# A change to a kernel

A Trainium2 kernel in Tile. Each change is traced through the code before it is run; then its result is given, and at the end why.

## The inputs

From the reference program:

~~~python
D_MODEL = 1024
BATCH = 1
SEQ = 1024
DEPTH = 2
EPS = 1e-6
MEM_LEN = 256
N_BRANCH = 4
A_WIDTH = 256
A_GROUPS = 4
A_GROUP_DIM = A_WIDTH // A_GROUPS
A_CHUNK = 128
B_HEADS = 8
B_NOPE = 64
B_ROPE = 32
B_QK_DIM = B_NOPE + B_ROPE
B_VDIM = 64
B_Q_RANK = 768
B_KV_RANK = 256
B_WIDTH = B_HEADS * B_VDIM
ATTN_BLOCK = 128
ROPE_THETA = 10000.0
C_WIDTH = 256
C_GROUP = 16
C_GROUPS = C_WIDTH // C_GROUP
C_STATE = 64
M_HEADS = 4
M_HEAD_DIM = 64
M_WIDTH = M_HEADS * M_HEAD_DIM
IN_SIZES = (A_WIDTH, A_WIDTH, A_WIDTH,
            B_Q_RANK, B_KV_RANK, B_ROPE, B_WIDTH,
            C_WIDTH, C_WIDTH,
            M_WIDTH, M_WIDTH,
            N_BRANCH * D_MODEL)
IN_WIDTH = sum(IN_SIZES)
kernel_name = "hybrid_gated_gmlp_mla_s5_memxattn"
~~~

The reference program's inputs, by name, type and shape:

~~~text
x: float32 [1, 1024, 1024]
mem: float32 [1, 256, 1024]
positions: int32 [1, 1024]
norm_g: float32 [2, 1024]
w_in: float32 [2, 1024, 7456]
b_merge: float32 [2, 4096]
a_norm_g: float32 [2, 256]
a_w_s: float32 [2, 4, 128, 128]
a_b_s: float32 [2, 4, 128]
b_q_norm_g: float32 [2, 768]
b_kv_norm_g: float32 [2, 256]
b_w_uq: float32 [2, 768, 768]
b_w_ukv: float32 [2, 256, 1024]
b_qk_g_q: float32 [2, 96]
b_qk_g_k: float32 [2, 96]
c_a_re: float32 [2, 16, 64]
c_a_im: float32 [2, 16, 64]
c_log_dt: float32 [2, 16]
c_b_re: float32 [2, 16, 64, 16]
c_b_im: float32 [2, 16, 64, 16]
c_c_re: float32 [2, 16, 16, 64]
c_c_im: float32 [2, 16, 16, 64]
c_d: float32 [2, 256]
c_w_glu: float32 [2, 256, 256]
c_b_glu: float32 [2, 256]
m_norm_g: float32 [2, 1024]
m_w_kv: float32 [2, 1024, 512]
m_qk_g_q: float32 [2, 64]
m_qk_g_k: float32 [2, 64]
w_br_a: float32 [2, 256, 1024]
w_br_b: float32 [2, 512, 1024]
w_br_c: float32 [2, 256, 1024]
w_br_m: float32 [2, 256, 1024]
w_out: float32 [2, 1024, 1024]
~~~

## The kernel

This version passes the check below. Parts that the changes do not touch are left out, as marked.

~~~python
import math
from contextlib import ExitStack
import concourse.bass as bass
import concourse.tile as tile
from concourse import mybir
from concourse.masks import make_identity
F32 = mybir.dt.float32
F32R = mybir.dt.float32r
BF16 = mybir.dt.bfloat16
I32 = mybir.dt.int32
AF = mybir.ActivationFunctionType
ALU = mybir.AluOpType
AX = mybir.AxisListType
MUL, ADD, SUB = ALU.mult, ALU.add, ALU.subtract
P = 128
D = 1024
S = 1024
EPS = 1e-6
NEG = -1.0e30
TWO_PI = 2.0 * math.pi
C1 = 6.28125
C2 = 1.9350051879882812e-3
C3 = TWO_PI - C1 - C2
MAGIC = 12582912.0
GELU_C = math.sqrt(2.0 / math.pi)
GELU_A = 0.044715
QK_SCALE = 96.0 ** -0.5
M_SCALE = 64.0 ** -0.5
B_CKV, B_CQ, B_CIN, B_BG, B_MG, B_CG, B_AU, B_AG, B_MQ, B_MRG = 0, 2, 8, 10, 14, 16, 18, 20, 22, 24
BR_KT = (2, 4, 2, 2)
BR_OFF = (0, 2, 6, 8)
CONSTS = (("norm_g", 8), ("b_merge", 32), ("gq_norm", 6), ("gkv_norm", 2), ("b_glu", 2), ("gm_norm", 8), ("gmq", 1), ("gmk", 1),
          ("b_s", 4), ("c_d", 16), ("c_a_re", 8), ("c_a_im", 8), ("c_log_dt", 8), ("gq_nope", 1), ("gk_nope", 1),
          ("gq_x1", 1), ("gq_x2", 1), ("gk_rope", 32))
class Trunk:
    def __init__(self, ctx, tc, a, out, depth):
        self.tc, self.nc, self.a, self.out, self.L = tc, tc.nc, a, out, depth
        mk = lambda **k: ctx.enter_context(tc.tile_pool(**k))
        self.cp = mk(name="cp", bufs=1)
        self.up = mk(name="up", bufs=NU)
        self.wp = mk(name="wp", bufs=2)
        self.bp = mk(name="bp", bufs=NBW)
# ... lines 43 to 45 left out
        self.pmm = mk(name="pmm", bufs=2, space=bass.MemoryType.PSUM)
# ... lines 47 to 49 left out
    def _n(self, base):
        self.nid += 1
        return f"{base}_{self.nid}"
    def U(self, base="u", dt=F32):
        n = self._n(base)
        UNAMES.add(n)
        return self.up.tile([P, 1024], dt, tag="u", name=n)
    def C(self, shape, base, dt=F32):
        n = self._n(base)
        return self.cp.tile(shape, dt, tag=n, name=n)
    def ss(self, n, base="s"):
        assert n <= 64
        t = self.sp.tile([P, 64], F32, tag="ss", name=self._n(base))
        return t[:, :n]
    def mm(self):
        return self.pmm.tile([P, 1024], F32, tag="mm", name=self._n("mm"))
    def tr(self):
        return self.ptr.tile([P, 512], F32, tag="tr", name=self._n("tr"))
    def pv(self):
        return self.ppv.tile([P, 512], F32, tag="pv", name=self._n("pv")) if self.ppv else self.tr()
    def psum(self, ctx, first):
        mk = lambda n, b: ctx.enter_context(self.tc.tile_pool(name=n, bufs=b, space=bass.MemoryType.PSUM))
        self.pbg = mk("pbg", 2 if first else 1)
        self.ppv = None if first else mk("ppv", 1)
    def tt(self, out, x, y, op, eng=None):
        (eng or self.nc.vector).tensor_tensor(out=out, in0=x, in1=y, op=op)
    def ts(self, out, x, s1, op0, s2=None, op1=None, eng=None):
        kw = {} if op1 is None else {"op1": op1}
        (eng or self.nc.vector).tensor_scalar(out=out, in0=x, scalar1=s1, scalar2=s2, op0=op0, **kw)
    def stt(self, out, x, s, y, op0, op1):
        self.nc.vector.scalar_tensor_tensor(out=out, in0=x, scalar=s, in1=y, op0=op0, op1=op1)
    def act(self, out, x, f, **k):
        self.nc.scalar.activation(out, x, f, **k)
    def split(self, hi, lo, src, gain=None, sub_eng=None):
        if gain is None:
            self.act(hi, src, AF.Copy)
            self.tt(lo, src, hi.bitcast(F32), SUB, eng=sub_eng)
        elif isinstance(gain, float):
            self.act(hi, src, AF.Copy, scale=gain)
            self.stt(lo, src, gain, hi.bitcast(F32), MUL, SUB)
        else:
            self.act(hi, src, AF.Identity, scale=gain)
            self.stt(lo, src, gain, hi.bitcast(F32), MUL, SUB)
    def rsqrt(self, x, n):
        y, h, t = self.ss(n, "ry"), self.ss(n, "rh"), self.ss(n, "rt")
        self.ts(y.bitcast(I32), x.bitcast(I32), 1, ALU.arith_shift_right)
        self.ts(y.bitcast(I32), y.bitcast(I32), -1, MUL, 0x5F3759DF, ADD)
        self.ts(h, x, -0.5, MUL)
        for _ in range(3):
            self.tt(t, y, y, MUL)
            self.tt(t, t, h, MUL)
            self.stt(y, t, 1.5, y, ADD, MUL)
        return y
    def sincos(self, sin, cos, x, n, tmp):
        k, r, b = tmp
        self.ts(k, x, 1.0 / TWO_PI, MUL, MAGIC, ADD)
        self.ts(k, k, MAGIC, SUB)
        self.stt(r, k, -C1, x, MUL, ADD)
        self.stt(r, k, -C2, r, MUL, ADD)
        self.stt(r, k, -C3, r, MUL, ADD)
        self.ts(r, r, math.pi, ALU.min, -math.pi, ALU.max)
        self.act(sin, r, AF.Sin)
        self.stt(b, r, -1.0, r, MUL, ALU.max)
        self.act(cos, b, AF.Sin, scale=-1.0, bias=self.half_pi)
    def wsplit(self, ap, n, gains=None, keep=False, bg=False, raw=None, eng=None):
        raw = (self.wraw(bg) if raw is None else raw)[:, :n]
        self.nc.sync.dma_start(out=raw, in_=ap)
        hi, lo = (self.U("wkh", F32R), self.U("wkl", F32R)) if keep else self.wpair(bg)
        if gains is None:
            self.nc.vector.tensor_copy(hi[:, :n], raw)
            self.tt(lo[:, :n], raw, hi[:, :n].bitcast(F32), SUB, eng=eng or self.nc.gpsimd)
        else:
            m = n // len(gains)
            for k, g in enumerate(gains):
                sl = slice(k * m, (k + 1) * m)
                self.split(hi[:, sl], lo[:, sl], raw[:, sl], gain=g)
        return hi, lo
    def wraw(self, bg=False):
        if bg:
            return self.bp.tile([P, 1024], F32, tag="br", bufs=1, name=self._n("br"))
        return self.wp.tile([P, 1024], F32, tag="wr", name=self._n("wr"))
    def wpair(self, bg=False):
        pool, x = (self.bp, "b") if bg else (self.wp, "w")
        return [pool.tile([P, 1024], F32R, tag=x + t, name=self._n(x + t)) for t in "hl"]
    def mmr(self, out, lhsT, rhs, start, stop):
        self.nc.tensor.matmul(out, lhsT, rhs, start=start, stop=stop)
    def block(self, w, xs, nkt):
        ps = self.mm()
        self.block_into(ps, w, 0, xs, nkt)
        return ps
    def block_into(self, ps, w, woff, xs, nkt, kts=None):
        hi, lo = w
        for kt in kts or range(nkt):
            sl = slice(woff + kt * P, woff + (kt + 1) * P)
            xh, xl = xs[kt]
            for j, (wa, xa) in enumerate(((hi, xh), (hi, xl), (lo, xh))):
                for h in range(2):
                    self.mmr(ps[:, h * 512:(h + 1) * 512], wa[:, sl], xa[:, h * 512:(h + 1) * 512],
                             kt == 0 and j == 0, kt == nkt - 1 and j == 2)
    def half_block(self, ps, w, xs, hs):
        hi, lo = w
        for kt in range(8):
            sl = slice(kt * P, (kt + 1) * P)
            xh, xl = xs[kt]
            self.mmr(ps, hi[:, sl], xh[:, hs], kt == 0, False)
            self.mmr(ps, hi[:, sl], xl[:, hs], False, False)
            self.mmr(ps, lo[:, sl], xh[:, hs], False, kt == 7)
    def cm(self, l, bi, xs):
        return self.block(self.wsplit(self.a["w_cm"][l, bi], 1024), xs, 8)
    def load_consts(self):
        a, L = self.a, self.L
        n = a["consts"].shape[1]
        pk = self.C([P, n], "consts")
        self.nc.sync.dma_start(out=pk, in_=a["consts"])
        at = 0
        for name, w in CONSTS:
            setattr(self, name, pk[:, at:at + w * L])
            at += w * L
        self.invf = pk[:, at:at + 16]
        self.invf_col = pk[:, at + 16:at + 17]
    def setup(self):
        nc, a, L = self.nc, self.a, self.L
        C = self.C
        self.ident = C([P, P], "ident")
        make_identity(nc, self.ident)
        self.identb = C([P, P], "identb", BF16)
        make_identity(nc, self.identb)
        self.ones = C([P, 1], "ones")
        nc.vector.memset(self.ones, 1.0)
        self.onesr = C([P, P], "onesr", F32R)
        nc.vector.tensor_copy(self.onesr, self.ones.to_broadcast([P, P]))
        self.zerob = C([P, P], "zerob", BF16)
        nc.gpsimd.memset(self.zerob, 0.0)
        self.maskb = C([P, P], "maskb", BF16)
        nc.gpsimd.memset(self.maskb, 0.0)
        nc.gpsimd.affine_select(out=self.maskb, in_=self.maskb, pattern=[[-1, P]], compare_op=ALU.is_ge,
                                fill=NEG, base=0, channel_multiplier=1)
        self.half_pi = C([P, 1], "hpi")
        nc.gpsimd.memset(self.half_pi, math.pi / 2)
        cols = self.U("cols")
        nc.gpsimd.memset(cols[:, 0:36], 0.0)
        self.sel2 = C([P, 2], "sel2")
        for sel, n, w in ((cols[:, 6:8], 2, 64), (cols[:, 16:24], 8, 16)):
            nc.gpsimd.memset(sel, 1.0)
            nc.gpsimd.affine_select(out=sel, in_=sel, pattern=[[-w, n]], compare_op=ALU.is_ge, fill=0.0,
                                    base=0, channel_multiplier=1)
            nc.gpsimd.affine_select(out=sel, in_=sel, pattern=[[w, n]], compare_op=ALU.is_ge, fill=0.0,
                                    base=w - 1, channel_multiplier=-1)
        nc.gpsimd.memset(cols[:, 34:35], 1.0)
        nc.vector.tensor_copy(self.sel2, cols[:, 6:8])
        self.selr = C([P, 36], "selr", F32R)
        nc.vector.tensor_copy(self.selr, cols[:, 0:36])
        self.cscr = self.dp.tile([256, 8, P], F32, name="cscr")
        self.yscr = self.dp.tile([256, 8, P], F32, name="yscr")
        self.gscr = self.dp.tile([2, P, S], F32, name="gscr")
        self.qscr = self.dp.tile([2, P, S], F32, name="qscr")
        self.xscr = self.dp.tile([8, P, S], F32, name="xscr")
        self.kscr = self.dp.tile([8, 96, S], F32, name="kscr")
        self.vscr = self.dp.tile([8, P, 8, 64], F32, name="vscr")
        self.q2scr = self.dp.tile([8, 96, S], F32, name="q2scr")
        self.rkscr = self.dp.tile([64, P], F32, name="rkscr")
        self.tabscr = self.dp.tile([2, P, S], F32, name="tabscr")
        self.ybscr = self.dp.tile([4, P, S], F32, name="ybscr")
        self.bgscr = self.dp.tile([len(BG), P, S], F32, name="bgscr")
        self.ysscr = self.dp.tile([8, P, S], F32, name="ysscr")
        self.riscr = self.dp.tile([6, 16, P], F32, name="riscr")
        self.ymscr = self.dp.tile([2, P, S], F32, name="ymscr")
    def setup_tables(self):
        nc, a, L = self.nc, self.a, self.L
        C = self.C
        shift = self.U("shift").rearrange("p (k j) -> p k j", k=8)
        nc.gpsimd.memset(shift, 0.0)
        idv = self.ident.rearrange("p (c s) -> p c s", c=16)
        for k in range(8):
            nc.vector.tensor_copy(shift[:, k].rearrange("p (c s) -> p c s", c=16)[:, :, 0:8 - k], idv[:, :, k:8])
        self.shscr = self.dp.tile([P, S], F32, name="shscr")
# ... lines 226 to 242 left out
        are, aim, ldt = self.c_a_re, self.c_a_im, self.c_log_dt
# ... lines 244 to 298 left out
    def make_xg(self, l, c, xt):
        hi, lo = self.U(f"xh{c}", F32R), self.U(f"xl{c}", F32R)
        self.split(hi, lo, xt, gain=self.norm_g[:, l * 8 + c:l * 8 + c + 1])
        if c == 0:
            self.xacc = self.wraw(True)
            self.xg = []
            if l == 0:
                self.tt(self.xacc, xt, xt, MUL, eng=self.nc.gpsimd)
            else:
                self.act(self.xacc, xt, AF.Square)
        else:
            sq = self.U("xsq")
            self.act(sq, xt, AF.Square)
            self.tt(self.xacc, self.xacc, sq, ADD, eng=self.nc.gpsimd)
        self.xg.append((hi, lo))
    def tok_sums(self, acc, nt=8):
        ps = self.pv()
        for t in range(nt):
            self.nc.tensor.matmul(ps[:, t:t + 1], acc[:, t * P:(t + 1) * P], self.ones, start=True, stop=True)
        return ps[:, :nt]
    def inv_rms(self, sums, n, width, pre=None):
        m = self.ss(n, "ms")
        if pre is None:
            self.ts(m, sums, 1.0 / width, MUL, EPS, ADD)
            return self.rsqrt(m, n)
        q = self.ss(n, "q")
        self.tt(q, pre, pre, MUL)
        self.tt(m, sums, q, MUL)
        self.ts(m, m, 1.0 / width, MUL, EPS, ADD)
        r = self.rsqrt(m, n)
        self.tt(r, r, pre, MUL)
        return r
    def keep(self, src, n, base):
        t = self.lp.tile([P, n], F32, tag=base, name=self._n(base))
        self.nc.vector.tensor_copy(t, src)
        return t
    def x_stats(self):
        self.rs = self.keep(self.inv_rms(self.tok_sums(self.xacc), 8, D), 8, "rs")
    def x_rows(self):
        hi, lo = self.U("dgh", F32R), self.U("dgl", F32R)
# ... lines 339 to 355 left out
    def s5_small(self, l):
# ... lines 357 to 370 left out
        up = [sd[:, i * 64:(i + 1) * 64].rearrange("p (a s) -> p a s", a=8) for i in range(4)]
        for s in range(8):
# ... lines 373 to 375 left out
            nc.vector.tensor_copy(up[3][:, :, s], self.powi[:, s + 1, o])
        nc.gpsimd.memset(sd[:, 256:768], 0.0)
        cbr, cbi = [sd[:, 256 + 256 * k:512 + 256 * k].rearrange("p (a c) -> p a c", a=8) for k in range(2)]
        for h in range(2):
# ... lines 380 to 383 left out
    def s5_tables(self, l, q):
        nc = self.nc
        bbr, bbi, Cr, Ci, up, cbr, cbi, gs = self.s5v
        pq = slice(4 * q, 4 * q + 4)
        g = nc.gpsimd
        hv = lambda z: (z[:, 0:512], z[:, 512:1024])
        v4 = lambda t: t.rearrange("p (a c s) -> p a s c", a=4, c=16)
        t0, t1 = hv(self.U("st"))
        def cprod(outr, outi, pr, pi, zr, zi, neg_i, eng):
            pr, pi = [x[:, pq].unsqueeze(3).to_broadcast([P, 4, 8, 16]) for x in (pr, pi)]
            zr, zi = [x[:, pq].unsqueeze(2).to_broadcast([P, 4, 8, 16]) for x in (zr, zi)]
            self.tt(v4(t0), pr, zr, MUL, eng=eng)
            self.tt(v4(t1), pi, zi, MUL, eng=eng)
            self.tt(outr, t0, t1, SUB, eng=eng)
            self.tt(v4(t0), pr, zi, MUL, eng=eng)
            self.tt(v4(t1), pi, zr, MUL, eng=eng)
            if neg_i:
                self.ts(t0, t0, -1.0, MUL, 0.0, ADD, eng=eng)
                self.tt(outi, t0, t1, SUB, eng=eng)
            else:
                self.tt(outi, t0, t1, ADD, eng=eng)
        Tr, Ti = hv(self.U("stt"))
        cprod(Tr, Ti, up[0], up[1], bbr, bbi, False, nc.vector)
# ... lines 407 to 409 left out
        for src, dst in ((Tr, wst[0]), (Ti, wst[1])):
            ps = self.tr()
            for k in range(4):
                nc.tensor.transpose(ps[:, k * P:(k + 1) * P], src[:, k * P:(k + 1) * P], self.ident)
            self.act(dst, ps, AF.Copy)
        ps = self.pv()
        for k in range(4):
            o_ = ps[:, k * 32:(k + 1) * 32]
            nc.tensor.matmul(o_, Tr[:, k * P:(k + 1) * P], cbr[:, 4 * q + k, :], start=True, stop=False)
            nc.tensor.matmul(o_, Ti[:, k * P:(k + 1) * P], cbi[:, 4 * q + k, :], start=False, stop=True)
        G = gs[:, q * 128:(q + 1) * 128]
        self.act(G, ps[:, 0:128], AF.Copy)
        mst, shift = self.U("mst"), self.U("shift")
        nc.sync.dma_start(out=shift, in_=self.shscr)
        for s4 in range(2):
            ps = self.tr()
            for j in range(4):
                sh = 7 - (4 * s4 + j)
                nc.tensor.matmul(ps[:, j * P:(j + 1) * P], shift[:, sh * P:(sh + 1) * P], G, start=True, stop=True)
            self.act(mst.rearrange("p (g c s) -> p s g c", g=8, c=16)[:, 4 * s4:4 * s4 + 4],
                     ps.rearrange("p (s g c) -> p s g c", s=4, g=8), AF.Copy)
# ... lines 431 to 438 left out
        while m < 128:
# ... lines 440 to 450 left out
            sib = si.unsqueeze(2).to_broadcast([P, 4, m])
            b0, b1 = [t[:, 0:4 * m].rearrange("p (a j) -> p a j", a=4) for t in (t0, t1)]
            self.tt(b0, x, srb, MUL, eng=g)
            self.tt(b1, y, sib, MUL, eng=g)
# ... lines 455 to 460 left out
    def s5_input(self, l):
        w = self.wcin if l == 0 else [self.wsplit(self.a["w_cm"][l, B_CIN + b], 1024) for b in range(2)]
        ps = [self.mm() for _ in range(2)]
        for kt in range(8):
            for b in range(2):
                self.block_into(ps[b], w[b], 0, self.xg, 8, (kt,))
        res = []
        for b in range(2):
            cr = self.U("cr")
            self.act(cr, ps[b], AF.Copy)
            res.append(cr)
        return res
    def s5_spread(self, cin):
        for b, cr in enumerate(cin):
            ct = self.U("ct")
            self.tt(ct.rearrange("p (s j) -> p j s", s=8), cr.rearrange("p (j s) -> p j s", s=8),
                    self.rsb.rearrange("p (j s) -> p j s", s=8), MUL)
            self.nc.sync.dma_start(out=self.cscr[b * P:(b + 1) * P].rearrange("c s j -> c (s j)"), in_=ct)
    def s5_scan(self, l, q, tabs):
# ... lines 480 to 487 left out
        for k in range(2):
            for p4 in range(4):
                for gh in range(2):
                    nc.tensor.matmul(ps[gh * 64:gh * 64 + 64, k * 512 + p4 * P:k * 512 + (p4 + 1) * P],
                                     wst[k][:, p4 * P + gh * 64:p4 * P + gh * 64 + 64],
                                     U8[:, 2 * p4 + gh, :], start=True, stop=True)
# ... lines 494 to 514 left out
        for q4 in range(2):
            ps = self.tr()
            for k in range(4):
# ... lines 518 to 520 left out
                o = ps[:, k * P:(k + 1) * P]
                nc.tensor.matmul(o, mst[:, g8 * P:(g8 + 1) * P], U8[:, g8, :], start=True, stop=False)
                nc.tensor.matmul(o[:, 1:P], cst[0][ph, p4 * P:(p4 + 1) * P], xr[ph, p4 * P:p4 * P + 127], start=False, stop=False)
                nc.tensor.matmul(o[:, 1:P], cst[1][ph, p4 * P:(p4 + 1) * P], xi[ph, p4 * P:p4 * P + 127], start=False, stop=True)
                self.stt(y[:, g8 * P:(g8 + 1) * P], U8[:, g8, :], self.c_d[:, l * 16 + g:l * 16 + g + 1], o, MUL, ADD)
        nc.sync.dma_start(out=self.yscr.rearrange("(g c) s j -> c s g j", c=16)[:, :, q * 8:q * 8 + 8, :], in_=y)
    def s5_glu(self, l):
        nc = self.nc
        yg, ys = [], []
        for b in range(2):
# ... lines 531 to 533 left out
            hi, lo = self.U("gch", F32R), self.U("gcl", F32R)
            self.split(hi, lo, y, gain=0.5)
            yg.append((hi, lo))
            ys.append(y)
# ... lines 538 to 545 left out
    def mem_kv(self, l):
# ... lines 547 to 549 left out
        for h in range(2):
            raw = self.U("mraw")
            nc.sync.dma_start(out=raw, in_=a["memT"][h])
            hi, lo = self.U("mh", F32R), self.U("ml", F32R)
            self.split(hi, lo, raw)
            sq = self.U("msq")
            self.act(sq, raw, AF.Square)
            rd = mrd[:, h * 256:(h + 1) * 256]
            nc.vector.reduce_sum(out=rd, in_=sq.rearrange("p (b m) -> p m b", b=4), axis=AX.X)
            mh.append(hi)
            ml.append(lo)
# ... lines 561 to 574 left out
        pv = ps.rearrange("p (t w) -> p t w", t=2)
        sq = self.U("ksq")
        sqv = sq[:, 0:512].rearrange("p (t w) -> p t w", t=2)
        self.act(sqv, pv[:, :, 0:256], AF.Square)
        ssk = self.ss(8, "ssk")
# ... lines 580 to 583 left out
        rk = self.inv_rms(ssk, 8, 64, pre)
        kn = sq[:, 512:1024].rearrange("p (t w) -> p t w", t=2)
        for t in range(2):
            self.tt(kn[:, t, :].rearrange("p (h d) -> p h d", h=4), pv[:, t, 0:256].rearrange("p (h d) -> p h d", h=4),
# ... lines 588 to 591 left out
        for t in range(2):
            self.split(mvk[:, t, 0], mvk[:, t, 1], pv[:, t, 256:512].rearrange("p (h d) -> p h d", h=4), gain=rsm[:, t:t + 1])
        pst = self.tr()
        for pr in range(2):
            for t in range(2):
                nc.tensor.transpose(pst[:, pr * 256 + t * P:pr * 256 + (t + 1) * P], kn[:, t, pr * P:(pr + 1) * P], self.ident)
        k2, kl = self.U("mk2", F32R), self.U("mkl", F32R)
        self.mk = k2, kl
# ... lines 600 to 607 left out
    def mq_stage(self, l):
        nc = self.nc
        ssm, sqs = self.ss(32, "ssm"), []
        for p in range(2):
            ps = self.cm(l, B_MQ + p, self.xg)
            sq = self.U("mqsq")
            self.act(sq, ps, AF.Square)
            q = self.U("mq")
            self.ts(q, ps, self.gmq[:, l:l + 1], MUL)
            nc.sync.dma_start(out=self.qscr[p], in_=q)
            sqs.append(sq)
        for p in range(2):
            nc.vector.tensor_copy(ssm.rearrange("p (t h) -> p t h", t=8)[:, :, 2 * p:2 * p + 2], self.head_sums(sqs[p], self.sel2, 2))
# ... lines 621 to 623 left out
        self.mqs = self.lp.tile([P, 32], F32, tag="mqs", name=self._n("mqs"))
        self.ts(self.mqs, r, M_SCALE, MUL)
    def krope(self, l):
# ... lines 627 to 646 left out
        for t in range(8):
            nc.tensor.transpose(pt[:, t * 64:(t + 1) * 64], kc[0:64, t * P:(t + 1) * P], self.ident[0:64, 0:64])
        v = [kr[:, i * 256:(i + 1) * 256] for i in range(4)]
        krv, k2, m1, m2 = [x.rearrange("p (t f) -> p t f", t=8) for x in v]
# ... lines 651 to 654 left out
        self.sspe = self.lp.tile([P, 8], F32, tag="sspe", name=self._n("sspe"))
        nc.vector.reduce_sum(out=self.sspe, in_=k2, axis=AX.X)
        self.krot = self.lp.tile([P, 8, 32], F32, tag="krot", name=self._n("krot"))
        cg, sg = self.rope_key_tables(l)
        self.tt(m1, krv, cg, MUL)
        self.tt(m2, krv, sg, MUL)
        self.tt(self.krot[:, :, 0:16], m1[:, :, 0:16], m2[:, :, 16:32], SUB)
        self.tt(self.krot[:, :, 16:32], m1[:, :, 16:32], m2[:, :, 0:16], ADD)
    def rope_key_tables(self, l):
        rt = self.U("rt")[:, 0:512].rearrange("p (n t a f) -> p n t a f", n=2, t=8, a=2)
        g = self.gk_rope[:, l * 32:(l + 1) * 32]
        res = []
        for k, tab in enumerate((self.cos, self.sin)):
            for h in range(2):
                self.tt(rt[:, k, :, h, :], tab.rearrange("p (t f) -> p t f", t=8),
                        g[:, h * 16:h * 16 + 16].unsqueeze(1).to_broadcast([P, 8, 16]), MUL)
            res.append(rt[:, k].rearrange("p t a f -> p t (a f)"))
        return res
    def rope_query_setup(self):
        nc = self.nc
        c, s = self.U("ropec"), self.U("ropes")
        pos, x = self.U("pos", I32), self.U("ang")
        nc.sync.dma_start(out=pos, in_=self.a["pos_b"])
        nc.vector.tensor_copy(x, pos)
        self.ts(x, x, self.invf_col, MUL)
        self.sincos(s, c, x, S, [self.U("rk"), self.U("rr"), self.U("rb")])
        for k, t in enumerate((c, s)):
            nc.sync.dma_start(out=self.tabscr[k], in_=t)
    def rope_query_tables(self):
        res = []
        for k in range(2):
            t = self.U("ropet")
            self.nc.sync.dma_start(out=t, in_=self.tabscr[k])
            res.append(t)
        return res
    def latents(self, l, first, n, base, gain, between=()):
        res = []
        for b in range(n):
            ps = self.cm(l, first + b, self.xg)
            if b < len(between):
                for f in between[b]:
                    f()
                self.mark(f"{base}{l}")
            hi, lo = self.U(f"{base}h{b}", F32R), self.U(f"{base}l{b}", F32R)
            if b == 0:
                acc = self.U(base + "acc")
                self.act(acc, ps, AF.Square)
            else:
                sq = self.U(base + "sq")
                self.act(sq, ps, AF.Square)
                self.tt(acc, acc, sq, ADD, eng=self.nc.gpsimd)
            self.split(hi, lo, ps, gain=gain[:, l * n + b:l * n + b + 1])
            res.append((hi, lo))
        return res, acc
    def head_sums(self, sq, sel, n):
        ps = self.pv()
        for t in range(8):
            self.nc.tensor.matmul(ps[:, t * n:(t + 1) * n], sq[:, t * P:(t + 1) * P], sel, start=True, stop=True)
        return ps[:, 0:8 * n].rearrange("p (t h) -> p t h", t=8)
    def q_stage(self, l, qacc):
        nc = self.nc
        c, s = self.rope_query_tables()
        w = lambda b: self.wsplit(self.a["b_w_uq"][l, b], 768)
        g = [t[:, l:l + 1] for t in (self.gq_x1, self.gq_x2)]
        dst = self.q2scr
        ps1 = self.block(w(0), self.cq, 6)
        ps2 = self.block(w(1), self.cq, 6)
        o1, t1, o2, t2 = [self.U("qr") for _ in range(4)]
        self.stt(o1, ps1, g[0], c, MUL, MUL)
        self.stt(t2, ps1, g[0], s, MUL, MUL)
        self.stt(t1, ps2, g[1], s, MUL, MUL)
        self.stt(o2, ps2, g[1], c, MUL, MUL)
        self.tt(o1, o1, t1, SUB, eng=nc.gpsimd)
        self.tt(o2, o2, t2, ADD, eng=nc.gpsimd)
        sq1, sq2 = self.U("qsq"), self.U("qsq")
        self.act(sq1, ps1, AF.Square)
        self.act(sq2, ps2, AF.Square)
        self.tt(sq1, sq1, sq2, ADD)
        for x, o in enumerate((o1, o2)):
            nc.sync.dma_start(out=dst[:, 64 + 16 * x:80 + 16 * x], in_=o)
        rows = [self.tr() for _ in range(2)]
        def sums(sq, at, first=False, last=False):
            hi, lo = self.U("sqh", F32R), self.U("sql", F32R)
            self.split(hi, lo, sq, sub_eng=nc.gpsimd)
            for k, part in enumerate((hi, lo)):
                for h in range(2):
                    self.mmr(rows[h][0:10], self.selr[:, at:at + 10], part[:, h * 512:(h + 1) * 512], first and k == 0, last and k == 1)
        sums(qacc, 26, first=True)
        sqs = [(sq1, 16)]
        for p in range(4):
            ps = self.block(w(2 + p), self.cq, 6)
            sq = self.U("qsq")
            self.act(sq, ps, AF.Square)
            q = self.U("q")
            self.ts(q, ps, self.gqk[:, l:l + 1], MUL)
            nc.sync.dma_start(out=dst[2 * p:2 * p + 2, 0:64], in_=q)
            sums(*sqs[p])
            sqs.append((sq, 6 - 2 * p))
        sums(*sqs[4], last=True)
        row = self.U("row")
        for h in range(2):
            self.act(row[0:10, h * 512:(h + 1) * 512], rows[h][0:10], AF.Copy)
        pt = self.mm()
        for t in range(8):
            nc.tensor.transpose(pt[:, t * 10:(t + 1) * 10], row[0:10, t * P:(t + 1) * P], self.ident[0:10, 0:10])
        pv = pt[:, 0:80].rearrange("p (t m) -> p m t", t=8)
        alq = self.inv_rms(pv[:, 8], 8, 768, self.rs)
        pre, ssq = self.ss(64, "pre"), self.ss(64, "ssq")
        v3 = lambda x: x.rearrange("p (h t) -> p h t", h=8)
        nc.vector.tensor_copy(v3(pre), alq.unsqueeze(1).to_broadcast([P, 8, 8]))
        nc.vector.tensor_copy(v3(ssq), pv[:, 0:8])
        r = self.inv_rms(ssq, 64, 96, pre)
        qs = self.lp.tile([P, 64], F32, tag="qs", name=self._n("qs"))
        self.ts(qs, r, QK_SCALE, MUL)
        self.qs = [qs[:, 16 * p:16 * p + 16] for p in range(4)]
    def v_stage(self, l):
        nc = self.nc
        wh, wl = self.wsplit(self.a["b_w_v"][l], 1024)
        for t in range(8):
            ps = self.tr()
            xsl = slice(t * P, (t + 1) * P)
            for kt in range(2):
                wsl = slice(kt * 512, (kt + 1) * 512)
                xh, xl = self.ckv[kt]
                self.mmr(ps, xh[:, xsl], wh[:, wsl], kt == 0, False)
                self.mmr(ps, xl[:, xsl], wh[:, wsl], False, False)
                self.mmr(ps, xh[:, xsl], wl[:, wsl], False, kt == 1)
            vt = self.U("vt")
            self.ts(vt[:, 0:512], ps, self.bkv[:, t:t + 1], MUL)
            nc.sync.dma_start(out=self.vscr[:, :, t, :].rearrange("h p d -> p h d"), in_=vt[:, 0:512].rearrange("p (h d) -> p h d", h=8))
    def k_stage(self, l, between):
        nc = self.nc
        w = self.wsplit(self.a["b_w_k"][l], 1024)
        kraw, sqs = [], []
        ssk = self.lp.tile([P, 64], F32, tag="ss64", name=self._n("ssk"))
        def sums(p):
            nc.vector.tensor_copy(ssk[:, p * 16:(p + 1) * 16].rearrange("p (h t) -> p t h", h=2),
                                  self.head_sums(sqs[p], self.sel2, 2))
        for p in range(4):
            ps = self.mm()
            self.block_into(ps, w, p * 256, self.ckv, 2)
            sq = self.U("ksq")
            self.act(sq, ps, AF.Square)
            sqs.append(sq)
            kr = self.U("kraw")
            self.act(kr, ps, AF.Copy)
            kraw.append(kr)
            if p:
                sums(p - 1)
        between()
        sums(3)
        v3 = lambda x: x.rearrange("p (h t) -> p h t", h=8)
        b8 = self.bkv.unsqueeze(1).to_broadcast([P, 8, 8])
        bb = self.ss(64, "bb")
        self.tt(v3(bb), b8, b8, MUL)
        self.tt(ssk, ssk, bb, MUL)
        self.tt(v3(ssk), v3(ssk), self.sspe.unsqueeze(1).to_broadcast([P, 8, 8]), ADD)
# ... lines 812 to 815 left out
        pt = self.tr()
        nc.tensor.transpose(pt[0:64, 0:P], fk, self.ident)
        fr = self.U("fkr")[0:64, 0:P]
        nc.vector.tensor_copy(fr, pt[0:64, 0:P])
# ... lines 820 to 826 left out
        for x in range(2):
            kro = self.U("kro")
            self.tt(kro.rearrange("p (t h f) -> p t h f", t=8, h=8),
                    self.krot[:, :, x * 16:x * 16 + 16].unsqueeze(2).to_broadcast([P, 8, 8, 16]),
                    rk.rearrange("p (h t) -> p t h", h=8).unsqueeze(3).to_broadcast([P, 8, 8, 16]), MUL, eng=nc.gpsimd)
            kt = self.U("krt")
            for tg in range(2):
                pt = self.tr()
                for j in range(4):
                    t = 4 * tg + j
                    nc.tensor.transpose(pt[:, j * P:(j + 1) * P], kro[:, t * P:(t + 1) * P], self.ident)
                self.act(kt[:, tg * 512:(tg + 1) * 512], pt, AF.Copy)
            nc.sync.dma_start(out=self.kscr[:, 64 + 16 * x:80 + 16 * x], in_=kt)
        for p in range(4):
            self.tt(kraw[p], kraw[p], rbs[p], MUL)
            nc.sync.dma_start(out=self.kscr[2 * p:2 * p + 2, 0:64], in_=kraw[p])
    def fetch(self, src, pair=None, raw=None, sub_eng=None):
        n = src.shape[0]
        raw = self.wraw() if raw is None else raw
        self.nc.sync.dma_start(out=raw[0:n], in_=src)
        hi, lo = pair or (self.U("fh", F32R), self.U("fl", F32R))
        self.split(hi[0:n], lo[0:n], raw[0:n], sub_eng=sub_eng or self.nc.gpsimd)
        return hi, lo
    def load_head(self, h):
        k = self.fetch(self.kscr[h])
        raw, v = self.wraw(), self.U("v", F32R)
        raw = raw[:, 0:512]
        self.nc.sync.dma_start(out=raw, in_=self.vscr[h].rearrange("p t d -> p (t d)"))
        vv = v.rearrange("p (t k d) -> p k t d", t=8, k=2)
        self.split(vv[:, 0], vv[:, 1], raw.rearrange("p (t d) -> p t d", t=8), sub_eng=self.nc.gpsimd)
        return k, v
    def load_q(self, h):
        return self.fetch(self.q2scr[h], self.wpair())
# ... lines 860 to 883 left out
    def attn_probs(self, scores):
        pts = []
        for ps, n, nm, sc, sm in scores:
            pr = self.U("pr")
            self.act(pr[:, 0:n], ps[:, 0:n], AF.Exp, bias=nm, scale=sc, accum_out=sm)
            pts.append(pr)
        return pts
    def sum_rows(self, sums, dst):
        nc = self.nc
        ri = self.ss(16, "ri")
        nc.vector.reciprocal(out=ri, in_=sums)
        pt = self.tr()
        nc.tensor.transpose(pt[0:16, 0:P], ri, self.ident)
        rows = self.U("rows")
        nc.vector.tensor_copy(rows[0:16, 0:P], pt[0:16, 0:P])
        nc.sync.dma_start(out=dst, in_=rows[0:16, 0:P])
    def attn_values(self, hh, b, pts, v, y, mid):
# ... lines 901 to 904 left out
        def turn(s2):
            pt = self.tr()
            for sj in range(2):
                st = 2 * s2 + sj
                for j in range(2):
# ... lines 910 to 912 left out
                    else:
                        nc.tensor.transpose(d, pts[j][:, st * P:(st + 1) * P], self.ident)
            pu = self.U("pT", F32R)
            self.split(pu[:, 0:512], pu[:, 512:1024], pt)
            return pu
        def add(s2, pu):
            for sj in range(2):
                st = 2 * s2 + sj
                vs = v[:, st * P:(st + 1) * P]
                ph, pl = pu[:, sj * 256:sj * 256 + 256], pu[:, 512 + sj * 256:512 + sj * 256 + 256]
                self.mmr(o, vs, ph, st == 0, False)
                self.mmr(o, vs, pl, False, st == 2 * b + 1)
# ... lines 925 to 935 left out
    def fold(self, y, o, hh):
        a, b = slice(hh * 64, hh * 64 + 64), slice(64 - hh * 64, 128 - hh * 64)
        for i in range(0, y.shape[1], 256):
            tmp = self.yp.tile([P, 256], F32, tag="yt", name=self._n("yt"))
            self.act(tmp[a], o[b, i:i + 256], AF.Copy)
            self.tt(y[a, i:i + 256], o[a, i:i + 256], tmp[a], ADD)
    def mem_q(self, head):
        nc = self.nc
        raw, q = self.wraw(), self.U("mq", F32R)
        hs = slice(head % 2 * 64, head % 2 * 64 + 64)
        nc.sync.dma_start(out=raw, in_=self.qscr[head // 2, hs].unsqueeze(0).to_broadcast([2, 64, S]))
        self.act(q, raw, AF.Copy)
        self.tt(q[64:128], raw[64:128], q[64:128].bitcast(F32), SUB)
        return q
# ... lines 950 to 964 left out
    def mem_probs(self, scores, sm):
        ps, nm, sc = scores
        pr = self.U("mpr")
        for j in range(4):
            self.act(pr[:, j * 256:(j + 1) * 256], ps[:, j * 256:(j + 1) * 256], AF.Exp,
                     bias=nm[:, j:j + 1], scale=sc[:, j:j + 1], accum_out=sm[:, j:j + 1])
        return pr
    def mem_values(self, head, c, pr, y):
        nc = self.nc
        pus = []
        for mt in range(2):
            pt = self.tr()
            for j in range(4):
                nc.tensor.transpose(pt[:, j * P:(j + 1) * P], pr[:, j * 256 + mt * P:j * 256 + (mt + 1) * P], self.ident)
            pu = self.U("pT", F32R)
            self.split(pu[:, 0:512], pu[:, 512:1024], pt)
            pus.append(pu)
        o = self.pv()
# ... lines 983 to 987 left out
    def mem_attention(self, l):
        steps = [(h, c) for h in range(4) for c in range(2)]
        qts = {}
        msum = self.lp.tile([P, 64], F32, tag="ss64", name=self._n("msum"))
        sums = [msum[:, 16 * p:16 * p + 16] for p in range(2)]
        def front(i):
            h, c = steps[i]
            at = h % 2 * 8 + 4 * c
            return self.mem_probs(self.mem_scores(h, c, qts[h]), sums[h // 2][:, at:at + 4])
        self.mark(f"mem{l}")
        qts[0] = self.mem_q(0)
        pr = front(0)
        for i, (h, c) in enumerate(steps):
            self.mark(f"mem{l}")
            if c == 0 and h < 3:
                qts[h + 1] = self.mem_q(h + 1)
            nxt = front(i + 1) if i + 1 < len(steps) else None
            if h % 2 == 0 and c == 0:
                y = self.U("ym")
            self.mem_values(h, c, pr, y)
            if h % 2 == 1 and c == 1:
                self.nc.sync.dma_start(out=self.ymscr[h // 2], in_=y)
                self.sum_rows(sums[h // 2], self.riscr[4 + h // 2])
            pr = nxt
            yield
    def attention(self, l):
        steps = [(h, b) for h in range(8) for b in range(4)]
        kv, qts, ys = {}, {}, {}
        sums = self.lp.tile([P, 64], F32, tag="ss64", name=self._n("asum"))
        def load(i):
            if i >= len(steps):
                return
            h, b = steps[i]
            if b == 0:
                qts[h] = self.load_q(h)
                kv[h] = self.load_head(h)
        def scores(i):
            h, b = steps[i]
            self.asum = sums[:, h // 2 * 16:h // 2 * 16 + 16]
            self.mark(f"scores{l}")
            return self.attn_scores(h, b, qts[h], kv[h][0])
# ... lines 1029 to 1031 left out
        for i, (h, b) in enumerate(steps):
# ... lines 1033 to 1037 left out
            def mid():
                if nxt is not None:
                    self.mark(f"probs{l}")
                    box.append(self.attn_probs(nxt))
                    self.mark(f"values{l}")
            self.mark(f"values{l}")
            self.attn_values(h % 2, b, pr, kv[h][1], ys[h], mid)
            if h % 2 == 1 and b == 3:
                self.nc.sync.dma_start(out=self.ybscr[h // 2], in_=ys[h])
                self.sum_rows(sums[:, h // 2 * 16:h // 2 * 16 + 16], self.riscr[h // 2])
                self.bg_gate(l, 1, h // 2)
            pr = box[0] if box else None
    def cmn(self, l, bi):
        t = self.U("cmn")
        self.tt(t, self.cm(l, bi, self.xg), self.rsb, MUL)
        return t
    def background(self, l, bi, bias=None, y=None, ri=None, dst=None):
        nc = self.nc
        ft = lambda n, dt=F32: self.fp.tile([P, S], dt, tag="ft", name=self._n(n))
        low = lambda: self.tc.high_priority(offset=-LOW)
        with self.tc.high_priority(offset=-1000):
            hi, lo = self.wsplit(self.a["w_cm"][l, bi], 1024, bg=True)
        x = ft("bgx")
        for h in range(2):
            hs = slice(h * 512, (h + 1) * 512)
            with low():
                ps = self.pbg.tile([P, 512], F32, tag="bg", name=self._n("bg"))
                self.half_block(ps, (hi, lo), self.xg, hs)
            self.tt(x[:, hs], ps, self.rsb[:, hs], MUL)
        with low():
            if y is None:
                self.act(x, x, AF.Tanh, scale=0.5, bias=bias)
# ... lines 1070 to 1084 left out
            nc.sync.dma_start(out=dst, in_=x)
    def bg_gate(self, l, br, b):
        bi = {1: B_BG, 2: B_CG, 3: B_MG}[br] + b
        y = {1: self.ybscr, 2: self.gscr, 3: self.ymscr}[br][b]
        self.mark(f"bgnd{l}")
        ri = {1: 0, 2: 0, 3: 4}[br] + b
        self.background(l, bi, y=y, ri=self.riscr[ri], dst=self.ysscr[BR_OFF[br] - 2 + b])
    def bg_merge(self, l, i, c):
        at = l * 32 + 8 * i + c
        self.mark(f"bgnd{l}")
        self.background(l, B_MRG + 8 * i + c, bias=self.bm_half[:, at:at + 1], dst=self.bgscr[BG.index((i, c))])
    def gated(self, br, own):
        ys = []
        for b in range(BR_KT[br]):
            pair = None
            if b < min(own, 2):
                pair = self.wpair(True)
            elif b < own:
                pair = [self.fp.tile([P, S], F32R, tag="ft", name=self._n("ys")) if 2 * b + k < 7 else self.U("ys", F32R)
                        for k in range(2)]
            ys.append(self.fetch(self.ysscr[BR_OFF[br] - 2 + b], pair, self.wraw(True), self.nc.vector))
        return ys
    def silu2(self, l, bi):
        x = self.cmn(l, bi)
        sg = self.U("sg")
        self.act(sg, x, AF.Tanh, scale=0.5)
        self.stt(sg, sg, 1.0, x, ADD, MUL)
        return sg
    def gelu2(self, out, x, tmp):
        self.act(tmp, x, AF.Square)
        self.ts(tmp, tmp, GELU_A, MUL, 1.0, ADD)
        self.tt(tmp, tmp, x, MUL)
        self.act(tmp, tmp, AF.Tanh, scale=GELU_C)
        self.stt(out, tmp, 1.0, x, ADD, MUL)
    def branch_a(self, l):
# ... lines 1120 to 1125 left out
        for tg in range(2):
# ... lines 1127 to 1150 left out
            for gg in range(2):
                dh = vh[gg].rearrange("p (g n c) -> p g n c", g=2, n=8)[:, :, 4 * tg:4 * tg + 4, :]
                dl = vl[gg].rearrange("p (g n c) -> p g n c", g=2, n=8)[:, :, 4 * tg:4 * tg + 4, :]
                for g2 in range(2):
                    self.act(dh[:, g2], vv[:, 2 * gg + g2], AF.Copy)
                    self.tt(dl[:, g2], vv[:, 2 * gg + g2], dh[:, g2].bitcast(F32), SUB, eng=nc.gpsimd)
        ws = self.U("ws")
        nc.sync.dma_start(out=ws[:, 0:512], in_=self.a["a_w_s"][l])
        wv = ws[:, 0:512].rearrange("p (g t) -> p g t", g=4)
        nc.gpsimd.affine_select(out=wv, in_=wv, pattern=[[0, 4], [1, P]], compare_op=ALU.is_ge, fill=0.0,
                                base=0, channel_multiplier=-1)
        wsr = self.U("wsr", F32R)
        self.split(wsr[:, 0:512], wsr[:, 512:1024], ws[:, 0:512], sub_eng=nc.gpsimd)
        ug = []
        for b in range(2):
            u, tmp = self.cmn(l, B_AU + b), self.U("aut")
            self.gelu2(u, u, tmp)
            sg = self.silu2(l, B_AG + b)
            self.tt(u, u, sg, MUL, eng=nc.gpsimd)
            ug.append(u)
        ya = []
        for b in range(2):
# ... lines 1173 to 1184 left out
            for h in range(2):
                pt = self.tr()
                for j in range(4):
                    n = 4 * h + j
                    nc.tensor.transpose(pt[:, j * P:(j + 1) * P], sA[:, n * P:(n + 1) * P], self.ident)
                self.stt(ug[b][:, h * 512:(h + 1) * 512], pt, 0.25, ug[b][:, h * 512:(h + 1) * 512], MUL, MUL)
            hi, lo = self.U("yah", F32R), self.U("yal", F32R)
            self.split(hi, lo, ug[b])
            ya.append((hi, lo))
        return ya
    def merge(self, l, i, ys, first=False, last=False, ahead=None):
# ... lines 1196 to 1203 left out
        def weights(c):
            off = (BR_OFF[i] * 8 + c * kt) * P
            return self.wsplit(self.a["w_br"][l][:, off:off + 1024], 1024, keep=True, raw=self.wraw(last),
                               eng=nc.vector if first and c == 0 else None)
        nxt = weights(0)
        for c in range(8):
# ... lines 1210 to 1227 left out
            else:
                self.stt(g, g, 1.0, psy, ADD, MUL)
                self.tt(self.mg[c], self.mg[c], g, ADD, eng=None if last else nc.gpsimd)
            if last:
                hi, lo = self.U(f"mh{c}", F32R), self.U(f"ml{c}", F32R)
                self.split(hi, lo, self.mg[c], gain=0.5)
                self.mgs.append((hi, lo))
        return res
    def mark(self, n):
        MARKS.append((self.nid + 1, n))
    def run(self):
        nc, a = self.nc, self.a
        warm = self.ss(1, "warm")
        nc.vector.memset(warm, 0.0)
        self.act(warm, warm, AF.Tanh)
        self.load_consts()
        self.mark("xg")
        self.wcin = [self.wsplit(a["w_cm"][0, B_CIN], 1024, eng=nc.vector)]
        xs = [self.U("x") for _ in range(8)]
        for c in range(8):
            nc.sync.dma_start(out=xs[c], in_=a["xT"][c])
            if c == 0:
                self.wcin.append(self.wsplit(a["w_cm"][0, B_CIN + 1], 1024))
        for c in range(8):
            self.make_xg(0, c, xs[c])
        self.mark("setup")
        self.setup()
        for l in range(self.L):
            part = ExitStack()
            self.psum(part, True)
            src = a["xT"] if l == 0 else self.xscr
            dst = self.out if l == self.L - 1 else self.xscr
            self.mark(f"s5in{l}")
            cin = self.s5_input(l)
            self.mark(f"xstats{l}")
            self.x_stats()
            if l == 0:
                self.mark("setup")
                self.setup_tables()
            self.mark(f"ckv{l}")
            self.ckv, kacc = self.latents(l, B_CKV, 2, "kv", self.gkv_norm, ((self.x_rows, lambda: self.s5_spread(cin)),))
            for i, c in BG[:NB1]:
                self.bg_merge(l, i, c)
            self.mark(f"s5tab{l}")
            self.s5_small(l)
            st = {0: self.s5_tables(l, 0)}
            self.mark(f"mq{l}")
            self.krope(l)
            self.mq_stage(l)
            self.bkv = self.keep(self.inv_rms(self.tok_sums(kacc), 8, 256, self.rs), 8, "bkv")
            def scan(q):
                self.mark(f"s5scan{l}")
                self.s5_scan(l, q, st[q])
            def glu():
                self.mark(f"glu{l}")
                self.s5_glu(l)
            scan(0)
            self.mark(f"s5tab{l}")
            st[1] = self.s5_tables(l, 1)
            self.mark(f"k{l}")
            self.k_stage(l, lambda: self.v_stage(l))
            scan(1)
            self.mark(f"memkv{l}")
            self.mem_kv(l)
            glu()
            if l == 0:
                self.mark("setup")
                self.rope_query_setup()
            for b in range(2):
                self.bg_gate(l, 2, b)
            for _ in self.mem_attention(l):
                pass
            for b in range(2):
                self.bg_gate(l, 3, b)
            for i, c in BG[NB1:NB2]:
                self.bg_merge(l, i, c)
            self.mark(f"cq{l}")
            self.cq, qacc = self.latents(l, B_CQ, 6, "cq", self.gq_norm)
            self.mark(f"qproj{l}")
            self.q_stage(l, qacc)
            part.close()
            part = ExitStack()
            self.psum(part, False)
            for i, c in BG[NB2:]:
                self.bg_merge(l, i, c)
            self.attention(l)
            self.mark(f"brA{l}")
            ysa = self.branch_a(l)
            self.mark(f"mergeA{l}")
            ys = self.merge(l, 0, ysa, first=True, ahead=(AH[0], lambda: self.gated(2, 2)))
            self.mark(f"mergeC{l}")
            ys = self.merge(l, 2, ys, ahead=(AH[1], lambda: self.gated(3, 0)))
            self.mark(f"mergeM{l}")
            ys = self.merge(l, 3, ys, ahead=(AH[2], lambda: self.gated(1, 4)))
            self.mark(f"mergeB{l}")
            self.merge(l, 1, ys, last=True)
            self.mark(f"out{l}")
            for c in range(8):
                xr = self.U("xres")
                nc.sync.dma_start(out=xr, in_=src[c])
                w = self.wsplit(a["w_out"][l, c], 1024)
                if l == self.L - 1 and c == 7:
                    for h in range(2):
                        hs = slice(h * 512, (h + 1) * 512)
                        ps = self.tr()
                        self.half_block(ps, w, self.mgs, hs)
                        self.tt(xr[:, hs], xr[:, hs], ps, ADD)
                        nc.sync.dma_start(out=dst[c][:, hs], in_=xr[:, hs])
                    continue
                ps = self.block(w, self.mgs, 8)
                self.tt(xr, xr, ps, ADD)
                nc.sync.dma_start(out=dst[c], in_=xr)
                if l < self.L - 1:
                    self.make_xg(l + 1, c, xr)
            part.close()
NU = 35
AH = (6, 4, 3)
NBW = 2
LOW = 100000
BG = [(1, c) for c in range(8)] + [(3, c) for c in range(6, 8)]
NB1 = 9
NB2 = 10
MARKS = []
UNAMES = set()
def trunk_kernel(tc, a, out, depth=2):
    with ExitStack() as ctx:
        t = Trunk(ctx, tc, a, out, depth)
        t.lp = ctx.enter_context(tc.tile_pool(name="lp", bufs=1))
        t.run()
def _layout(i):
    import numpy as np
    f = {k: np.asarray(v) for k, v in i.items()}
    L = f["w_in"].shape[0]
    A = np.ascontiguousarray
    r = {}
    r["xT"] = A(f["x"][0].T.reshape(8, P, S))
    m = f["mem"][0].T.reshape(2, 4, P, 256)
    r["memT"] = A(m.transpose(0, 2, 1, 3).reshape(2, P, 1024))
    r["positions"] = A(f["positions"][0].reshape(8, P).T)
    half = 16
    freq = np.float32(10000.0) ** (-np.arange(half, dtype=np.float32) / np.float32(half))
    r["inv_freq"] = np.concatenate([np.broadcast_to(freq, (P, half)), np.tile(freq, 8)[:, None]], axis=1)
    r["pos_b"] = A(np.broadcast_to(f["positions"], (P, S)))
    def pcol(v, n):
        return A(v.reshape(L, n, P).transpose(2, 0, 1).reshape(P, L * n))
    r["norm_g"] = pcol(f["norm_g"], 8)
# ... lines 1374 to 1378 left out
    r["gmq"] = A(np.tile(f["m_qk_g_q"].T, (2, 1)))
    r["gmk"] = A(np.tile(f["m_qk_g_k"].T, (2, 1)))
    r["b_s"] = A(f["a_b_s"].transpose(2, 0, 1).reshape(P, L * 4))
    r["c_d"] = A(np.repeat(f["c_d"].reshape(L, 16, 16).transpose(2, 0, 1).reshape(16, L * 16), 8, axis=0))
    r["gq_nope"] = np.tile(f["b_qk_g_q"][:, :64].T, (2, 1))
    r["gk_nope"] = np.tile(f["b_qk_g_k"][:, :64].T, (2, 1))
    r["gq_x1"] = np.tile(f["b_qk_g_q"][:, 64:80].T, (8, 1))
    r["gq_x2"] = np.tile(f["b_qk_g_q"][:, 80:96].T, (8, 1))
    r["gk_rope"] = np.broadcast_to(f["b_qk_g_k"][:, 64:].reshape(1, L * 32), (P, L * 32))
    def st(v):
        return A(v.reshape(L, 8, 2, 64).transpose(2, 3, 0, 1).reshape(P, L * 8))
# ... lines 1390 to 1393 left out
    def stb(v):
        return v.reshape(L, 8, 2, 64, 16).transpose(0, 2, 3, 1, 4).reshape(L, P, 128)
# ... lines 1396 to 1399 left out
    at = 0
# ... lines 1401 to 1404 left out
    def kmaj(v, kt):
        return A(v.reshape(L, kt, P, -1).transpose(0, 2, 1, 3).reshape(L, P, -1))
    def blocks(v, kt, n):
        return A(v.reshape(L, kt, P, -1, n).transpose(0, 3, 2, 1, 4).reshape(L, -1, P, kt * n))
# ... lines 1409 to 1425 left out
    br = []
# ... lines 1427 to 1431 left out
def kernel(**inputs):
# ... lines 1433 to 1438 left out
    for name, v in arrs.items():
        arrays[f"in_{name}_dram"] = v
        aps[name] = nc.dram_tensor(f"in_{name}_dram", v.shape, mybir.dt.from_np(v.dtype), kind="ExternalInput").ap()
    out = nc.dram_tensor("out_0_dram", (8, P, S), F32, kind="ExternalOutput").ap()
    with tile.TileContext(nc) as tc:
        trunk_kernel(tc, aps, out)
    res = run_bass_kernel_spmd(nc, [arrays], core_ids=[0])
# ... lines 1446 to 1448 left out
~~~

## The check

Each version is built for the chip and then run in the instruction-level simulator with its race detector on. The run must end, and the outputs must be finite and agree with the reference within bounds. A version can fail by a data race, a semaphore race, a deadlock, NaN or inf, wrong values, a read of memory that it has not written, or a refusal by the build. The simulator fills memory that was never written with NaN and refuses most reads of bytes that still belong to an earlier tile. Tile gives a tile its slot at its first write; tiles of one tag take their slots in the order in which the code first writes them, while other ready work may be reordered; a deadlock over slots is found when the kernel is built. The race detector takes semaphore waits and drains, with what follows from them, as order. Queue order serves between TensorE's matmuls and transposes, except in the row-tile case below; on another engine it does not order a compute instruction's write after an earlier compute instruction's read, whatever the distance. It also counts as data races, when nothing orders them, two engines on one PSUM bank and 32-partition quadrant, reads included; two matmuls from different row tiles of one tiling mode into one bank and quadrant; and two Pool instructions in which different Q7 cores both read or both write the same 16 partitions, the cores being counted from each operand's start partition. A wait on an engine's compute instruction covers its earlier compute instructions. Most reads of SBUF or PSUM bytes last written under another tensor's name are refused, padding included.

## Change 1, to the kernel above

~~~diff
--- before.py
+++ after.py
@@ -132,7 +132,7 @@
         pool, x = (self.bp, "b") if bg else (self.wp, "w")
         return [pool.tile([P, 1024], F32R, tag=x + t, name=self._n(x + t)) for t in "hl"]
     def mmr(self, out, lhsT, rhs, start, stop):
-        self.nc.tensor.matmul(out, lhsT, rhs, start=start, stop=stop)
+        self.last_mm = self.nc.tensor.matmul(out, lhsT, rhs, start=start, stop=stop)
     def block(self, w, xs, nkt):
         ps = self.mm()
         self.block_into(ps, w, 0, xs, nkt)
@@ -743,6 +743,7 @@
         sqs = [(sq1, 16)]
         for p in range(4):
             ps = self.block(w(2 + p), self.cq, 6)
+            self.after_q = self.last_mm.ins
             sq = self.U("qsq")
             self.act(sq, ps, AF.Square)
             q = self.U("q")
@@ -1295,16 +1296,17 @@
                 self.rope_query_setup()
             for b in range(2):
                 self.bg_gate(l, 2, b)
-            for _ in self.mem_attention(l):
-                pass
-            for b in range(2):
-                self.bg_gate(l, 3, b)
             for i, c in BG[NB1:NB2]:
                 self.bg_merge(l, i, c)
             self.mark(f"cq{l}")
             self.cq, qacc = self.latents(l, B_CQ, 6, "cq", self.gq_norm)
             self.mark(f"qproj{l}")
             self.q_stage(l, qacc)
+            with self.tc.issue_after(self.after_q):
+                for _ in self.mem_attention(l):
+                    pass
+            for b in range(2):
+                self.bg_gate(l, 3, b)
             part.close()
             part = ExitStack()
             self.psum(part, False)
~~~

### Trace

1. Hunks in order.
 - `mmr`: the matmul's return value is stored in `self.last_mm`; operands are unchanged.
 - `q_stage`: after each of the four nope blocks, `self.after_q = self.last_mm.ins`.
 - `run`: `mem_attention` and both `bg_gate(l, 3, b)` move from before `BG[NB1:NB2]`, `latents(... "cq")` and `q_stage` to after them. `mem_attention` sits under `issue_after(self.after_q)`. This touches tag "u" (35 slots), `ss64`, tags tr and mm, `qscr`, `ymscr` and `riscr[4..5]`.

2. Is the recorded instruction the intended one? `block` issues only `mmr` calls, through `block_into`, and `after_q` is taken on the next line. No background `half_block` call can come between them in the code. After p=3 it names the last matmul of kt=5, j=2, h=1. It is a TensorE matmul, already traced when `issue_after` opens.

3. Can the new edges form a cycle by themselves? They run from that matmul to the TensorE instructions of `mem_attention`, all traced later. Nothing in `q_stage` reads `ymscr`, `msum` or another output of `mem_attention`, so the edges add no data cycle. Slots are a separate question.

4. Are the moved DRAM reads still behind their writers? `bg_gate(l, 3, b)` reads `ymscr[b]` and `riscr[4+b]`. Both are written in `mem_attention`, at h=1, c=1 for b=0 and at h=3, c=1 for b=1, and that code still precedes the gates. `qscr` is written in `mq_stage`, well before. The order is kept by tracked dependencies.

5. Does `ss64` (lp, bufs=1) still rotate? The order remains `ssk`, `msum`, `asum`. `q_stage` takes its own `ss(64)` from tag `ss` and `qs` from lp under tag `qs`. `msum` is last read by `sum_rows`, before `attention` writes `asum`. That holds.

6. Which "u" tiles now stay live across the cq work? `mem_kv` makes `k2, kl = self.U("mk2", F32R), self.U("mkl", F32R)` and sets `self.mk = k2, kl`. `mem_scores` and part of `mem_kv` are left out. `self.mk` exists on the object to hand the memory keys to the attention that now follows `q_stage`; no printed line between them uses it. The memory values `mvk` must likewise survive, though their allocation is not printed. The floor used here is 2 slots, without `mvk`.

7. Count at `q_stage` entry, layer 0.
 - `self.xg` has 8 hi/lo pairs = 16 tiles. It is still needed by `bg_merge`, `cmn` in `branch_a` and the later gates.
 - `self.cq` has 6 pairs = 12 tiles, needed until block `w(5)`.
 - `qacc` is 1 tile, read later by `sums(qacc, 26, first=True)`.
 - Memory keys: 2 tiles.
 The total is 31 of 35. During `latents`, one transient `cqsq` also fits.

8. First writes inside `q_stage`, in code order. `c` and `s` from `rope_query_tables` make 33. Weights use pool wp and do not count. Then `self.stt(o1, ps1, g[0], c, MUL, MUL)` makes 34, and `self.stt(t2, ps1, g[0], s, MUL, MUL)` makes 35. Next, `self.stt(t1, ps2, g[1], s, MUL, MUL)` needs slot 36.

9. Can any slot come free before `t1` is written?
 - `c` is still to be read by `o2`'s write, which comes after `t1` in tag order.
 - `s` is read by the `t1` write itself.
 - `o1` waits on `self.tt(o1, o1, t1, SUB, ...)`.
 - `t2` waits on `self.tt(o2, o2, t2, ADD, ...)`.
 - `qacc` needs `sqh`/`sql`, which are later "u" tiles.
 - `cq` needs the later blocks; their `sq`, `q` and `sqh` tiles come after `t1`.
 - `xg` is needed into the layer's merges.
 - `mk` needs `mem_attention`, whose first "u" tile, `mem_q`'s `mq`, comes after `t1` in the tag's order and whose TensorE work is also held behind `after_q`.
 Every holder waits on `t1` itself or on a tile later than `t1`.

10. Does this count agree with the passing code? There `mem_attention` was finished before `latents`, so the keys were gone: 16+12+1+2+4 = 35, exactly `NU`. After `o1 -= t1` and `o2 += t2`, four slots (`t1`, `t2`, `c`, `s`) come free for `sq1` and `sq2`. There is no slack, so even one additional live tile blocks `o2`; two block `t1`, and with `mvk` as a third it would be `t2`.

11. Could reordering rescue it? First writes within a tag follow code order, so background work in pools bp and fp may go ahead but frees no "u" slot. The remaining moved items (PSUM tags, `wraw`) are released by ordinary readers.

12. Weighing: the data order of the moved reads is sound and the `issue_after` edges form no cycle alone. The slot shortage in `q_stage` at layer 0 is met on every schedule, while the kernel is being built. The forecast is a build-time deadlock over tag "u".

Verdict before the run: it deadlocks (chance of passing: 4 in 100).

### Result

The version deadlocked.

~~~text
DeadlockException: Deadlock detected!
Tile qr_488_3120 (needed by I-3124, InstTensorScalarPtr from kernel.py::80) is waiting for a slot of tag 'u' of pool 'up' (bufs=35); all of that tag's slots are held by cqacc_442_2716, cqh0_440_2714, cqh1_447_2775, cqh2_454_2837, cqh3_461_2899, cqh4_468_2961, cqh5_475_3023, cql0_441_2715, cql1_448_2776, cql2_455_2838, cql3_462_2900, cql4_469_2962, cql5_476_3024, mk2_390_2373, mkl_391_2374, mv_388_2363, ropet_478_3030, ropet_479_3032, rsb_86_533, xh0_17_120, xh1_20_126, xh2_23_133, xh3_26_140, xh4_29_147, xh5_32_154, xh6_35_161, xh7_38_168, xl0_18_121, xl1_21_127, xl2_24_134, xl3_27_141, xl4_30 [cut]
Tile mm_501_3153 (needed by I-3154, InstMatmult from kernel.py::135) is waiting for a slot of tag 'mm' of pool 'pmm' (bufs=2); all of that tag's slots are held by mm_483_3040, mm_487_3083.
Tile wh_515_3261 (needed by I-3263, InstTensorCopy from kernel.py::119) is waiting for a slot of tag 'wh' of pool 'wp' (bufs=2); all of that tag's slots are held by wh_499_3149, wh_507_3205.
Tile wr_548_3440 (needed by I-3442, InstDMACopy from kernel.py::947) is waiting for a slot of tag 'wr' of pool 'wp' (bufs=2); all of that tag's slots are held by wr_514_3259, wr_522_3315.
Tile br_1242_6235 (needed by I-6236, InstDMACopy from kernel.py::116) is waiting for a slot of tag 'br' of pool 'bp' (bufs=1); all of that tag's slots are held by br_1113_5694.
Tile bh_1114_5696 (needed by I-5698, InstTensorCopy from kernel.py::119) is waiting for a slot of tag 'bh' of pool 'bp' (bufs=2); all of that tag's slots are held by bh_824_4536, bh_969_5116.
If the tiles on a line above must be live at the same time, raise bufs= for their tag or give some of them another tag.
  line 1445, in kernel: with tile.TileContext(nc) as tc:
~~~

## Trying a fix

Steps 6 to 9 found this shortage. Adding `mv_388` and uncounted `rsb_86` makes 35 holders, with `xl5` to `xl7` inferred behind the cut, so `qr_488`, which is `o1`, already waits. Moving `mem_kv` behind `q_stage` removes three holders without enlarging the pool.

~~~diff
--- before.py
+++ after.py
@@ -1289,6 +1289,4 @@
             self.k_stage(l, lambda: self.v_stage(l))
             scan(1)
-            self.mark(f"memkv{l}")
-            self.mem_kv(l)
             glu()
             if l == 0:
@@ -1303,4 +1301,6 @@
             self.mark(f"qproj{l}")
             self.q_stage(l, qacc)
+            self.mark(f"memkv{l}")
+            self.mem_kv(l)
             with self.tc.issue_after(self.after_q):
                 for _ in self.mem_attention(l):
~~~

At `o1` the holders are 16 `xg`, `rsb`, 12 `cq`, `qacc` and two `ropet`: 32. `o1`, `t2` and `t1` make 35, then `o1 -= t1` frees a slot for `o2`, as in the passing order. `mem_kv` then starts with 17 long-lived tiles, and the first PSUM pools are still open. The risk is a hidden dependence or small-tile lifetime in its left-out lines; the printed ones show none, so a pass is likely. Chance of passing: 84 in 100.

The patched version passed the check.

The run confirms that moving `mem_kv` behind `q_stage` clears the deadlock and shows no second fault; it was not run on a chip. The patch cures the fault and keeps the change's order. It gives up starting `mem_kv` before the query projection. The forecast's "`o1 -= t1` frees a slot for `o2`" is not the first release: `s` is free once `t1` is written. `mem_kv` is partly left out, so its independence rested on the printed lines.

## Why change 1 failed

First writes of one tag follow code order, so a tile that is held until a later first write of the same tag cannot make room for an earlier one. The memory tiles were such holders: their last readers sat behind `q_stage`. That ordering alone closes the cycle, so the `issue_after` edges are not needed for it.

Before the change, `mem_attention` came ahead of `latents` and released those tiles before the query work.

On a chip. The build stops while the instructions are being ordered, so no program exists and nothing reaches a chip.

The trace in hindsight. Steps 6 and 9 decided it: memory tiles held across `q_stage` while their readers sit behind it in tag order.

False details:
- Step 7: "The total is 31 of 35". It is 33: `rsb` and `mv` are missing.
- Step 8: the rope tables "make 33", then `t1` "needs slot 36". They make 35, and `o1` is the 36th.
- Step 10: "16+12+1+2+4 = 35" leaves out `rsb`. The peak was 16+12+1+1+2+3 = 35 at `t1`, with `s` free for `o2` after it. So "even one additional live tile blocks `o2`" is wrong: one more blocks `t1`. "two block `t1`" is wrong too: two more block `t2`. With three, "it would be `t2`" is wrong: `o1` blocks. Nor do "four slots" come free for `sq1` and `sq2`: `o2` takes one of them, which leaves three.

Step 7 rested on left-out lines of `mem_kv` and `x_rows`; the message settles both, naming `mv_388` and `rsb_86`. The patched version shows that the memory tiles can be made after `q_stage`, so the move of `mem_attention` itself did not have to be taken back.

To carry over. When a consumer is moved behind a stage that fills a shared tag, list every tile of that tag live across the stage, including long-lived ones such as `rsb`. Then, at each first write that finds every slot taken, look for a holder whose release needs neither that tile nor a later one of the same tag. If nothing up to the consumer's new place reads what the producer of the held tiles writes, the producer's own inputs stay unchanged and take no slots of that tag across the stage, and its tiles fit at the new place, the producer can move along with the consumer.
